# A change to a kernel

A Trainium2 kernel in Tile for eight cores. Each change is traced through the code before it is run; then its result is given, and at the end why.

## The inputs

From the reference program:

~~~python
D_MODEL = 1024
BATCH = 1
SEQ = 512
DEPTH = 2
CHUNK = 64
Q_BLOCK = 128
HEAD_DIM = 64
N_HEADS_DIFF = 4
DIFF_V_DIM = 2 * HEAD_DIM
N_HEADS_SB = 8
N_HEADS_FOX = 8
W_DIFF = N_HEADS_DIFF * DIFF_V_DIM
W_SB = N_HEADS_SB * HEAD_DIM
W_FOX = N_HEADS_FOX * HEAD_DIM
D_MIX = W_DIFF + W_SB + W_FOX
ROT_DIM = HEAD_DIM // 4
ROPE_THETA = 500000.0
NORM_EPS = 1e-6
IN_SPLITS = [W_DIFF, W_DIFF, W_DIFF, W_DIFF,
             W_SB, W_SB, W_SB, W_SB,
             W_FOX, W_FOX, W_FOX, W_FOX,
             N_HEADS_FOX]
D_IN = sum(IN_SPLITS)
kernel_name = "hybrid_diff_stickbreak_fox_block"
_drawn_inputs = setup_float32
def setup_float32(seed: int = 0) -> dict:
    key = jax.random.key(0)
    ks = jax.random.split(key, 8)
    x = jax.random.normal(ks[0], (BATCH, SEQ, D_MODEL), jnp.float32)
    w_in = jax.random.normal(ks[1], (DEPTH, D_MODEL, D_IN), jnp.float32) * D_MODEL ** -0.5
    forget_bias = jax.random.uniform(ks[2], (DEPTH, N_HEADS_FOX), jnp.float32, minval=1.0, maxval=4.0)
    diff_lambda = 0.1 * jax.random.normal(ks[3], (DEPTH, 4, HEAD_DIM), jnp.float32)
    diff_subln = 1.0 + 0.02 * jax.random.normal(ks[4], (DEPTH, DIFF_V_DIM), jnp.float32)
    w_out = jax.random.normal(ks[5], (DEPTH, D_MIX, D_MODEL), jnp.float32) * D_MIX ** -0.5
    pre_norm = 1.0 + 0.02 * jax.random.normal(ks[6], (DEPTH, D_MODEL), jnp.float32)
    post_norm = 1.0 + 0.02 * jax.random.normal(ks[7], (DEPTH, D_MODEL), jnp.float32)
    return {"x": x, "w_in": w_in, "forget_bias": forget_bias, "diff_lambda": diff_lambda,
            "diff_subln": diff_subln, "w_out": w_out, "pre_norm": pre_norm, "post_norm": post_norm}
def setup_float32(seed=0):
    import zlib
    import numpy as np
    out = dict(_drawn_inputs(seed))
    spreads = {}
    factors = {'diff_subln': 10.127}
    for name, (base, spread) in spreads.items():
        noise = np.random.default_rng([zlib.crc32(name.encode()), seed]).standard_normal(out[name].shape)
        drawn = base * np.exp(spread * noise) if base else spread * noise
        out[name] = __import__('jax').numpy.asarray(drawn.astype(out[name].dtype))
    for name, factor in factors.items():
        out[name] = (out[name] * factor).astype(out[name].dtype)
    return out
def setup_inputs():
    return {k: jnp.asarray(v).astype(jnp.bfloat16) for k, v in setup_float32(0).items()}
~~~

## The kernel

This version passes the check below.

~~~python
import math
from contextlib import ExitStack
import ml_dtypes
import numpy as np
import concourse.bass as bass
from concourse import mybir
from concourse.replica_groups import get_cc_xor_peer_info
AF = mybir.ActivationFunctionType
OP = mybir.AluOpType
BF = mybir.dt.bfloat16
F32 = mybir.dt.float32
X = mybir.AxisListType.X
G8 = [list(range(8))]
EPS = 1e-6
NEG = -1e30
BIG = 1e18
def input_shard_spec():
    return {}
def _bank(parts):
    off, o = {}, 0
    for name, a in parts:
        off[name] = (o, a.shape[1])
        o += a.shape[1]
    return off, np.concatenate([a for _, a in parts], axis=1).astype(ml_dtypes.bfloat16)
def _consts():
    p = np.arange(128)[:, None]
    f = np.arange(128)[None, :]
    masks = [
        ("cmask", np.where(f > p, NEG, 0.0)),
        ("dmask", np.where((p < 64) & (f[:, 64:] >= 64), NEG, 0.0)),
        ("smask", np.where(p >= f, NEG, 0.0)),
        ("ltri", np.where(p >= f, -1.0, 0.0)),
        ("tri", np.where(p <= f, 1.0, 0.0)),
    ]
    inv = 500000.0 ** (-np.arange(0, 16, 2, dtype=np.float64) / 16)
    ang = np.arange(512)[None, :] * inv[:, None]
    rope = np.zeros((2, 16, 2, 512))
    for b, s in ((0, 0.125), (1, 1.0)):
        for d in (0, 8):
            rope[b, d:d + 8, 0] = np.cos(ang) * s
            rope[b, d:d + 8, 1] = np.sin(ang) * (-s if d == 0 else s)
    return _bank(masks) + (rope.astype(ml_dtypes.bfloat16),)
def kernel(tc, ins, outs):
    nc = tc.nc
    x, w_in, w_out = ins["x"][0], ins["w_in"], ins["w_out"]
    out = outs[0][0]
    COFF, cdata, rdata = _consts()
    cdram = nc.inline_tensor(cdata, name="cbank")
    roped = nc.inline_tensor(rdata.reshape(32, 1024), name="ropebank")
    eyed = nc.inline_tensor(np.eye(128).astype(ml_dtypes.bfloat16), name="eyebank")
    pp = np.arange(128)
    paird = nc.inline_tensor(np.where(pp[:, None] % 64 == pp[None, :] % 64, 1.0 / 1024, 0.0).astype(np.float32),
                             name="pairbank")
    comp = np.zeros((8, 128, 2), np.float32)
    for r in range(8):
        comp[r, :, 0] = 1.0 if r % 2 == 0 else 0.0
        comp[r, :, 1] = 0.0 if r % 2 == 0 else -1.0
    compd = nc.inline_tensor(comp, name="compbank")
    nc.scalar.preload_act_table_set("natural_log_exp_and_others")
    with ExitStack() as es:
        cp = es.enter_context(tc.sbuf_pool(name="const", bufs=1))
        wp = es.enter_context(tc.sbuf_pool(name="w", bufs=1))
        ap_ = es.enter_context(tc.sbuf_pool(name="act", bufs=1))
        wk = es.enter_context(tc.sbuf_pool(name="work", bufs=1))
        sm = es.enter_context(tc.sbuf_pool(name="small", bufs=4))
        pR = es.enter_context(tc.psum_pool(name="pR", bufs=2))
        pS = es.enter_context(tc.psum_pool(name="pS", bufs=3))
        pZ = es.enter_context(tc.psum_pool(name="pZ", bufs=3))
        def rbank():
            return pR.tile([128, 512], F32, name="r")
        def sbank():
            return pS.tile([128, 512], F32, name="s")
        def zbank():
            return pZ.tile([128, 512], F32, name="z")
        gains = [cp.tile([128, 2, 512], BF, name=f"gain{i}") for i in range(2)]
        gpre = [gains[0][:, l, :] for l in range(2)]
        gpost = [gains[1][:, l, :] for l in range(2)]
        def by_half(ap):
            return ap.rearrange("o (h c) -> h o c", h=2).to_broadcast([2, 64, 512])
        cb = cp.tile([128, cdata.shape[1]], BF, name="cb")
        triones = cp.tile([128, 512], BF, name="triones")
        pairf = cp.tile([128, 128], F32, name="pairf")
        ident = cp.tile([128, 128], BF, name="ident")
        pid = nc.sync.partition_id()
        rope = cp.tile([128, 2, 512], BF, name="rope")
        gath = [cp.tile([128, 8, 256], BF, name=f"gath{i}") for i in range(2)]
        warmt = cp.tile([128, 512], BF, name="warmt")
        nc.gpsimd.memset(warmt[:], 0.0)
        nc.gpsimd.memset(rope[:, 1, :], 0.0)
        nc.gpsimd.memset(rope[0:64, 0, :], 0.125)
        nc.gpsimd.memset(rope[64:128, 0, :], 1.0)
        xo = cp.tile([128, 512], BF, name="xo")
        nc.sync.dma_start(out=xo[:], in_=x[bass.ds(pid * 64, 64), :].rearrange("t (h c) -> h t c", h=2))
        nc.scalar.dma_start(out=pairf[:], in_=paird[:, :])
        nc.scalar.dma_start(out=ident[:], in_=eyed[:, :])
        nc.sync.dma_start(out=gpre[0], in_=by_half(ins["pre_norm"][0:1, :]))
        lv = cp.tile([128, 2, 4, 64], BF, name="lv")
        nc.gpsimd.dma_start(
            out=lv[:].rearrange("p a b c -> p (a b c)"),
            in_=ins["diff_lambda"].rearrange("(o a) b c -> o (a b c)", o=1).to_broadcast([128, 512]))
        queue = []
        depths = [4]
        def ld(dst, src):
            depth = depths[0]
            d = nc.sync.dma_start(out=dst, in_=src)
            queue.append(d)
            if len(queue) > depth:
                tc.add_manual_dep(d.ins, queue[-1 - depth].ins.name,
                                  mybir.DependencyInfo(mybir.DependencyClass.Sync, mybir.DependencyReason.DATA),
                                  reason="keep the queue short")
        def C(name, a=0, b=None):
            o, n = COFF[name]
            return cb[:, o + a:o + (n if b is None else b)]
        W = []
        for l in range(2):
            W.append(dict(
                qk=[wp.tile([128, 8, 128], BF, name=f"wqk{l}{i}") for i in range(4)],
                v=wp.tile([128, 8, 257], BF, name=f"wv{l}"),
                ga=wp.tile([128, 8, 512], BF, name=f"wga{l}"),
                o=wp.tile([128, 12, 1024], BF, name=f"wo{l}"),
            ))
        def wr(l):
            return w_in[l].rearrange("(k p) n -> p k n", p=128)
        qbase = [(0, 512), (2048, 2560), (4096, 4608), (3584, 5632)]
        def load_T(l, T):
            for half in range(2):
                ld(W[l]["qk"][T][:, :, 64 * half:64 * half + 64], wr(l)[:, :, bass.ds(pid * 64 + qbase[T][half], 64)])
        def load_ff(l):
            with nc.allow_non_contiguous_dma(reason="one forget column"):
                ld(W[l]["v"][:, :, 256:257], wr(l)[:, :, bass.ds(pid + 6144, 1)])
        def load_v(l):
            v, s = W[l]["v"], wr(l)
            ld(v[:, :, 0:64], s[:, :, bass.ds(pid * 64 + 3072, 64)])
            ld(v[:, :, 128:256], s[:, :, bass.ds((pid // 2) * 128 + 1024, 128)])
            ld(v[:, :, 64:128], s[:, :, bass.ds(pid * 64 + 5120, 64)])
        def load_ga(l):
            for i in range(4):
                ld(W[l]["ga"][:, 2 * i:2 * i + 2, :], wr(l)[:, 2 * i:2 * i + 2, 1536:2048])
        def load_wo(l):
            for m in range(4):
                ld(W[l]["o"][:, m, :], w_out[l, 128 * m:128 * m + 128, :])
            for m in range(4):
                for i in range(2):
                    r0 = 512 + 512 * i + 128 * m
                    ld(W[l]["o"][64 * i:64 * i + 64, 4 + 2 * m:6 + 2 * m, :],
                       w_out[l, r0:r0 + 128, :].rearrange("(k p) n -> p k n", p=64))
        fb = cp.tile([128, 2], BF, name="fb")
        subl = cp.tile([128, 2], BF, name="subl")
        cmp_ = cp.tile([128, 2], F32, name="cmp")
        load_T(0, 0)
        load_T(0, 1)
        for b in range(2):
            nc.sync.dma_start(out=rope[64 * b:64 * b + 16, :, :],
                              in_=roped[16 * b:16 * b + 16, :].rearrange("p (a c) -> p a c", a=2))
        with nc.allow_non_contiguous_dma(reason="small columns"):
            nc.sync.dma_start(out=cmp_[:], in_=compd[bass.ds(pid, 1), :, :].rearrange("o p c -> (o p) c"))
            nc.sync.dma_start(out=subl[:], in_=ins["diff_subln"].rearrange("l p -> p l"))
            nc.sync.dma_start(out=fb[:], in_=ins["forget_bias"][:, bass.ds(pid, 1)].rearrange("l o -> o l")
                              .to_broadcast([128, 2]))
        n0 = len(queue)
        depths[0] = 5
        load_T(0, 2)
        ld(cb[:], cdram[:, :])
        load_ff(0)
        load_v(0)
        behind_gather = queue[n0:]
        ld(triones[:, 0:128], cdram[:, COFF["tri"][0]:COFF["tri"][0] + 128])
        load_T(0, 3)
        load_ga(0)
        ld(gpre[1], by_half(ins["pre_norm"][1:2, :]))
        for l in range(2):
            ld(gpost[l], by_half(ins["post_norm"][l:l + 1, :]))
        load_wo(0)
        depths[0] = 3
        n0 = len(queue)
        load_T(1, 0)
        next_layer = queue[n0:]
        load_T(1, 1)
        load_ga(1)
        load_T(1, 2)
        n0 = len(queue)
        load_ff(1)
        load_v(1)
        behind_gather = [behind_gather, queue[n0:]]
        QS, KS = [ap_.tile([64, 512], BF, name=n) for n in ("QS", "KS")]
        QD, KD = [ap_.tile([128, 512], BF, name=n)[64:128, :] for n in ("QD", "KD")]
        QF, KF = [ap_.tile([64, 512], BF, name=n) for n in ("QF", "KF")]
        V = ap_.tile([128, 4, 256], BF, name="V")
        negone = cp.tile([128, 128], BF, name="negone")
        mean = cp.tile([128, 128], BF, name="mean")
        nc.gpsimd.memset(negone[:], -1.0)
        nc.gpsimd.memset(triones[:, 128:512], 1.0)
        nc.gpsimd.memset(mean[:], 1.0 / 128)
        epst = cp.tile([128, 1], F32, name="epst")
        nc.vector.memset(epst[:], EPS)
        tiny = cp.tile([128, 1], F32, name="tiny")
        nc.vector.memset(tiny[:], 2.0 ** -64)
        ln64 = cp.tile([128, 1], F32, name="ln64")
        nc.vector.memset(ln64[:], -64 * math.log(2.0))
        onet = cp.tile([128, 1], F32, name="onet")
        nc.vector.memset(onet[:], 1.0)
        lam = cp.tile([128, 2], F32, name="lam")
        coef = cp.tile([128, 2], F32, name="coef")
        sublf = cp.tile([128, 2], F32, name="sublf")
        lprod = cp.tile([128, 2, 2, 64], F32, name="lprod")
        lsum = cp.tile([128, 4], F32, name="lsum")
        lexp = cp.tile([128, 2, 2], F32, name="lexp")
        def small_setup():
            nc.vector.tensor_mul(lprod[:], lv[:, :, 0::2, :], lv[:, :, 1::2, :])
            nc.vector.tensor_reduce(lsum[:], lprod[:].rearrange("p a b c -> p (a b) c"), X, OP.add)
            nc.scalar.activation(lexp[:].rearrange("p a b -> p (a b)"), lsum[:], AF.Exp)
            nc.vector.tensor_sub(lam[:].unsqueeze(2), lexp[:, :, 0:1], lexp[:, :, 1:2])
            for l in range(2):
                li = 0.8 - 0.6 * math.exp(-0.3 * l)
                nc.vector.tensor_scalar(lam[:, l:l + 1], lam[:, l:l + 1], li, None, OP.add)
                nc.vector.tensor_scalar(coef[:, l:l + 1], lam[:, l:l + 1], cmp_[:, 1:2], cmp_[:, 0:1], OP.mult, OP.add)
                nc.vector.tensor_scalar(sublf[:, l:l + 1], subl[:, l:l + 1], 1.0 - li, None, OP.mult)
        xg = cp.tile([128, 512], F32, name="xg")
        def rsqrt_of(src, bias=None):
            lg = sm.tile([128, 1], F32, name="lg")
            nc.scalar.activation(lg[:], src, AF.Ln, bias=epst[:] if bias is None else bias)
            rs = sm.tile([128, 1], F32, name="rs")
            nc.scalar.activation(rs[:], lg[:], AF.Exp, scale=-0.5)
            return rs
        st = [cp.tile([128, 3, 4], F32, name=f"st{l}") for l in range(2)]
        nc.vector.memset(st[0][:, 1:3, 3:4], 0.0)
        def send_h(l, rs):
            h = wk.tile([128, 512], BF, name="h")
            hown = [wk.tile([128, 2, 2, 64], BF, name=f"hown{i}") for i in range(2)]
            hT = [ap_.tile([128, 4, 512], BF, name=f"hT{l}{i}") for i in range(2)]
            pts = []
            halves = [slice(256 * i, 256 * i + 256) for i in range(2)]
            if l == 1:
                for s in halves:
                    nc.vector.scalar_tensor_tensor(hp[:, s], ygg[:, s], r1[:], xg[:, s], OP.mult, OP.add)
            for i, s in enumerate(halves):
                if l == 0:
                    nc.vector.scalar_tensor_tensor(h[:, s], xo[:, s], rs[:], gpre[l][:, s], OP.mult, OP.mult)
                elif i == 0:
                    nc.vector.tensor_scalar(h[:, s], hp[:, s], rs[:], None, OP.mult)
                else:
                    nc.scalar.activation(h[:, s], hp[:, s], AF.Copy, scale=rs[:])
                ptf = rbank()
                pt = ptf[:].bitcast(BF)
                pts.append(pt)
                for c in range(2):
                    c0 = 256 * i + 128 * c
                    nc.tensor.transpose(pt[:, 128 * c:128 * c + 128], h[:, c0:c0 + 128], ident[:])
            nc.scalar.copy(hown[0][:].rearrange("p h c t -> p c h t"),
                           pts[0][:, 0:256].rearrange("p (c h t) -> p c h t", c=2, h=2))
            last = nc.vector.tensor_copy(hown[1][:].rearrange("p h c t -> p c h t"),
                           pts[1][:, 0:256].rearrange("p (c h t) -> p c h t", c=2, h=2))
            for d in behind_gather[l]:
                tc.add_manual_dep(d.ins, last.ins.name,
                                  mybir.DependencyInfo(mybir.DependencyClass.Sync, mybir.DependencyReason.DATA),
                                  reason="keep the gather's way free")
            if l == 0:
                small_setup()
            else:
                nc.vector.scalar_tensor_tensor(xn[:], yg[:], r1[:], xo[:], OP.mult, OP.add)
            wps = sbank() if l == 0 else None
            for _ in range(6 if l == 0 else 0):
                nc.tensor.matmul(wps[:], lhsT=warmt[:, 0:128], rhs=warmt[:], start=True, stop=True)
            with tc.collective(replica_groups=G8, shared_outs=[hT[0][:], hT[1][:]], sems=2) as cc:
                inc = [cc.remote_dma_broadcast_einops(hT[i][:], hown[i][:].rearrange("p h c t -> p (h c) t"),
                                                      remote_sem=cc.sems[i], repeat="R p k t -> S p k (R t)")
                       for i in range(2)]
                for i in range(2):
                    cc.wait_inc(cc.sems[i], inc[i], acquire=[hT[i][:]])
            order = []
            for i in range(2):
                for hf in range(2):
                    for c in range(2):
                        order.append((4 * hf + 2 * i + c, i, 2 * hf + c))
            return order, hT, hown
        by_hand = es.enter_context(ExitStack())
        by_hand.enter_context(tc.manual_schedule(engines={mybir.EngineType.PE, mybir.EngineType.Activation,
                                                          mybir.EngineType.DVE, mybir.EngineType.Pool}))
        wps = rbank()
        for _ in range(4):
            nc.tensor.matmul(wps[:], lhsT=warmt[:, 0:128], rhs=warmt[:], start=True, stop=True)
        junk = wk.tile([128, 512], BF, name="junk")
        nc.scalar.activation(junk[:], xo[:], AF.Square, accum_out=st[0][:, 0, 3:4])
        ps0 = rbank()
        nc.tensor.matmul(ps0[:, 0:1], lhsT=pairf[:], rhs=st[0][:, 0, 3:4], start=True, stop=True)
        for _ in range(3):
            nc.tensor.matmul(wps[:], lhsT=warmt[:, 0:128], rhs=warmt[:], start=True, stop=True)
        rs = rsqrt_of(ps0[:, 0:1])
        xcur = xo
        zloc = [(0, 0), (1, 0), (2, 0), (2, 256)]
        zw = [512, 384, 384]
        sloc = [(2, 256), (2, 0), (1, 0), (0, 0)]
        poff = [0, 128, 384, 768]
        for l in range(2):
            w = W[l]
            order, hT, hown = send_h(l, rs)
            def mm_h(ps_ap, T, oi):
                k, i, s = order[oi]
                return nc.tensor.matmul(ps_ap, lhsT=w["qk"][T][:, k, :], rhs=hT[i][:, s, :], start=(oi == 0),
                                        stop=(oi == 7))
            class Silu:
                def __init__(self, ps, n, tag, scale=None):
                    self.ps, self.scale = ps, scale
                    self.e = wk.tile([128, n], F32, name=f"ge{tag}")
                    self.out = wk.tile([128, n], BF if scale is None else F32, name=f"sg{tag}")
                    self.parts = [slice(0, n)]
                    for s_ in self.parts:
                        nc.scalar.activation(self.e[:, s_], ps[:, s_], AF.Exp, scale=-1.0)
                def sigmoid(self):
                    for s_ in self.parts:
                        nc.scalar.activation(self.e[:, s_], self.e[:, s_], AF.Ln, bias=tiny[:], scale=2.0 ** -64)
                    for s_ in self.parts:
                        nc.scalar.activation(self.e[:, s_], self.e[:, s_], AF.Exp, scale=-1.0, bias=ln64[:])
                def mul(self):
                    for s_ in self.parts:
                        if self.scale is None:
                            nc.vector.tensor_mul(self.out[:, s_], self.e[:, s_], self.ps[:, s_])
                        else:
                            nc.vector.scalar_tensor_tensor(self.out[:, s_], self.e[:, s_], self.scale,
                                                           self.ps[:, s_], OP.mult, OP.mult)
                    return self.out
            def warm(n, rhs):
                ps = sbank()
                for _ in range(n):
                    nc.tensor.matmul(ps[:], lhsT=ident[:], rhs=rhs, start=True, stop=True)
            def gate_mm():
                psg = zbank()
                for hh in range(4):
                    for oi, (k, i, s) in enumerate(order):
                        nc.tensor.matmul(psg[:, 64 * hh:64 * hh + 64], lhsT=w["ga"][:, k, 128 * hh:128 * hh + 128],
                                         rhs=hown[i][:, s // 2, s % 2, :], start=(oi == 0), stop=(oi == 7))
                return psg[:, 0:256]
            if l == 1:
                sga = Silu(gate_mm(), 256, "a", sublf[:, l:l + 1])
                warm(3, A[0][:])
                sga.sigmoid()
                sga.mul()
            p0, p1 = rbank(), rbank()
            for half in range(2):
                for ps, T in ((p0, 0), (p1, 1)):
                    for oi in range(4 * half, 4 * half + 4):
                        first_mm = mm_h(ps[:], T, oi)
            if l == 1:
                depths[0] = 3
                n0 = len(queue)
                load_T(1, 3)
                load_wo(1)
                for d in queue[n0:]:
                    tc.add_manual_dep(d.ins, first_mm.ins.name,
                                      mybir.DependencyInfo(mybir.DependencyClass.Sync, mybir.DependencyReason.DATA),
                                      reason="keep the gather's way free")
            R0 = wk.tile([128, 512], BF, name="R0")
            nc.scalar.copy(R0[:], p0[:])
            sh = wk.tile([128, 512], BF, name="ropesh")
            nc.vector.stream_shuffle(sh[:], R0[:], list(range(8, 16)) + list(range(0, 8)) + list(range(16, 32)))
            t1 = wk.tile([128, 512], BF, name="ropet1")
            nc.vector.tensor_mul(t1[:], R0[:], rope[:, 0, :])
            t2 = wk.tile([128, 512], BF, name="ropet2")
            nc.vector.tensor_mul(t2[:], sh[:], rope[:, 1, :])
            nc.vector.tensor_add(QD, t1[0:64, :], t2[0:64, :])
            nc.vector.tensor_add(KD, t1[64:128, :], t2[64:128, :])
            nc.scalar.activation(QS[:], p1[0:64, :], AF.Copy, scale=0.125)
            nc.scalar.copy(KS[:], p1[64:128, :])
            p2 = rbank()
            for oi in range(8):
                mm_h(p2[:], 2, oi)
            nc.scalar.activation(QF[:], p2[0:64, :], AF.Copy, scale=0.125)
            nc.scalar.copy(KF[:], p2[64:128, :])
            nu = sm.tile([128, 4], F32, name="nu")
            def vproj(t):
                ps = rbank()
                for oi, (k, i, s) in enumerate(order):
                    nc.tensor.matmul(ps[:, 0:257], lhsT=hT[i][:, s, 128 * t:128 * t + 128], rhs=w["v"][:, k, :],
                                     start=(oi == 0), stop=(oi == 7))
                return ps
            def v_ff(t, ps):
                nc.vector.tensor_scalar(nu[:, t:t + 1], ps[:, 256:257], fb[:, l:l + 1], -1.0, OP.add, OP.mult)
            def vevac(t, ps):
                if t < 2:
                    nc.scalar.copy(V[:, t, :], ps[:, 0:256])
                else:
                    nc.vector.tensor_copy(V[:, t, :], ps[:, 0:256])
            zb = [zbank() for _ in range(3)]
            def zap(j, q0=None):
                b, o = zloc[j]
                q0 = j * 128 if q0 is None else q0
                return zb[b][:, o + q0 - j * 128:o + 512 - j * 128]
            sp = [wk.tile([128, 512], BF, name=f"sp{b}") for b in range(3)]
            sbe = [wk.tile([128, 512], F32, name=f"sbe{b}") for b in range(3)]
            def spap(j, q0=None):
                b, o = zloc[j]
                q0 = j * 128 if q0 is None else q0
                return sp[b][:, o + q0 - j * 128:o + 512 - j * 128]
            def z_mm(j):
                nc.tensor.matmul(zap(j), lhsT=KS[:, 128 * j:128 * j + 128], rhs=QS[:, 128 * j:512],
                                 start=(j != 3), stop=True, skip_group_check=True)
            def z_mask():
                for j in (2, 3, 1, 0):
                    b, o = zloc[j]
                    nc.tensor.matmul(zb[b][:, o:o + 128], lhsT=ident[:], rhs=C("smask"), start=False, stop=True,
                                     skip_group_check=True)
            def z_exp(b):
                nc.scalar.activation(sbe[b][:, 0:zw[b]], zb[b][:, 0:zw[b]], AF.Exp)
            def z_min(b):
                nc.vector.tensor_scalar(sbe[b][:, 0:zw[b]], sbe[b][:, 0:zw[b]], BIG, None, OP.min)
            def z_ln(b):
                nc.scalar.activation(sbe[b][:, 0:zw[b]], sbe[b][:, 0:zw[b]], AF.Ln, bias=onet[:])
            def z_sp(b):
                nc.vector.tensor_max(sp[b][:, 0:zw[b]], zb[b][:, 0:zw[b]], sbe[b][:, 0:zw[b]])
            class Softmax:
                def __init__(self, Q, K, mask, coefc, tag):
                    self.Q, self.K, self.mask, self.coefc, self.tag = Q, K, mask, coefc, tag
                    self.sb = [sbank() for _ in range(3)]
                    self.P = wk.tile([128, 1280], BF, name=f"P{tag}")
                    self.nm = sm.tile([128, 4], F32, name=f"nm{tag}")
                    self.rsum = sm.tile([128, 4], F32, name=f"rsum{tag}")
                    self.rinv = sm.tile([128, 4], F32, name=f"rinv{tag}")
                    self.PT = [None] * 4
                def S(self, i):
                    b, o = sloc[i]
                    return self.sb[b][:, o:o + 128 * (i + 1)]
                def Pi(self, i):
                    return self.P[:, poff[i]:poff[i] + 128 * (i + 1)]
                def forget(self, i, f_):
                    S = self.S(i)
                    for b in range(i + 1):
                        lt = f_[:, b:b + 1].to_broadcast([128, 128])
                        nc.tensor.matmul(S[:, 128 * b:128 * (i + 1)], lhsT=lt, rhs=triones[:, 0:128 * (i + 1 - b)],
                                         start=False, stop=True, skip_group_check=True)
                def score(self, i):
                    nc.tensor.matmul(self.S(i), lhsT=self.Q[:, 128 * i:128 * i + 128],
                                     rhs=self.K[:, 0:128 * (i + 1)], start=(i != 0), stop=True,
                                     skip_group_check=True)
                def masks(self, ii=(3, 2, 1, 0)):
                    m = 128 if self.mask == "cmask" else 64
                    for i in ii:
                        S, n = self.S(i), 128 * (i + 1)
                        nc.tensor.matmul(S[:, n - m:n], lhsT=ident[:], rhs=C(self.mask), start=False, stop=True,
                                         skip_group_check=True)
                def max(self, i):
                    nc.vector.tensor_reduce(self.nm[:, i:i + 1], self.S(i), X, OP.max, negate=True)
                def exp(self, i):
                    nc.scalar.activation(self.Pi(i), self.S(i), AF.Exp, bias=self.nm[:, i:i + 1],
                                         accum_out=self.rsum[:, i:i + 1])
                def norm(self, i, eng=nc.vector):
                    nc.vector.reciprocal(self.rinv[:, i:i + 1], self.rsum[:, i:i + 1])
                    if self.coefc is None:
                        eng.tensor_scalar(self.Pi(i), self.Pi(i), self.rinv[:, i:i + 1], None, OP.mult)
                    else:
                        eng.tensor_scalar(self.Pi(i), self.Pi(i), self.rinv[:, i:i + 1], self.coefc, OP.mult, OP.mult)
                def transpose(self, js, bank):
                    ptf = bank()
                    pt = ptf[:].bitcast(BF)
                    n = sum(512 - 128 * j for j in js)
                    t = wk.tile([128, n], BF, name=f"PT{self.tag}{js[0]}")
                    o = 0
                    for j in js:
                        self.PT[j] = t[:, o:o + 512 - 128 * j]
                        for i in range(j, 4):
                            nc.tensor.transpose(pt[:, o:o + 128],
                                                self.P[:, poff[i] + 128 * j:poff[i] + 128 * j + 128], ident[:])
                            o += 128
                    return t, pt[:, 0:n]
            D = Softmax(QD, KD, "dmask", coef[:, l:l + 1], "d")
            for j, i in ((2, 1), (3, 0), (1, 2), (0, 3)):
                z_mm(j)
                D.score(i)
            z_mask()
            D.masks()
            for b in (2, 1, 0):
                z_exp(b)
            v0 = vproj(0)
            D.max(3)
            z_min(2)
            z_ln(2)
            z_min(1)
            v_ff(0, v0)
            vevac(0, v0)
            D.exp(3)
            v1 = vproj(1)
            z_ln(1)
            D.max(2)
            z_min(0)
            v_ff(1, v1)
            vevac(1, v1)
            D.exp(2)
            v2 = vproj(2)
            z_sp(2)
            z_ln(0)
            D.norm(3, nc.gpsimd)
            D.max(1)
            D.max(0)
            D.exp(1)
            D.norm(2, nc.gpsimd)
            v_ff(2, v2)
            vevac(2, v2)
            v3 = vproj(3)
            F = Softmax(QF, KF, "cmask", None, "f")
            for i in (3, 2, 1, 0):
                F.score(i)
            fe = sm.tile([128, 4], F32, name="fe")
            fs = sm.tile([128, 4], BF, name="fs")
            v_ff(3, v3)
            nc.scalar.activation(fe[:], nu[:], AF.Exp)
            D.exp(0)
            z_sp(1)
            nc.vector.tensor_scalar(fe[:], fe[:], BIG, None, OP.min)
            nc.scalar.activation(fe[:], fe[:], AF.Ln, bias=onet[:])
            D.norm(1, nc.gpsimd)
            D.norm(0, nc.gpsimd)
            if l == 0:
                nc.gpsimd.tensor_mul(xg[:], xo[:], gpre[1])
            nc.vector.tensor_max(fs[:], fe[:], nu[:])
            nc.scalar.copy(V[:, 3, :], v3[:, 0:256])
            z_sp(0)
            def z_cum(j):
                for jj in range(3, j - 1, -1):
                    lt = C("ltri") if jj == j else negone[:]
                    nc.tensor.matmul(zap(j, 128 * jj), lhsT=lt, rhs=spap(jj), start=False, stop=True,
                                     skip_group_check=True)
            z_cum(3)
            z_cum(2)
            for i in (3, 2, 1, 0):
                F.forget(i, fs)
                F.masks((i,))
            z_cum(1)
            td = [D.transpose((2, 3), rbank)]
            z_cum(0)
            A = [wk.tile([128, 512], BF, name=f"A{b}") for b in range(3)]
            def a_exp(b):
                nc.scalar.activation(A[b][:, 0:zw[b]], zb[b][:, 0:zw[b]], AF.Exp)
            p3 = rbank()
            for oi in range(8):
                mm_h(p3[:], 3, oi)
            td.append(D.transpose((0, 1), sbank))
            a_exp(2)
            F.max(3)
            F.exp(3)
            F.max(2)
            F.exp(2)
            F.max(1)
            F.max(0)
            a_exp(1)
            F.exp(1)
            F.exp(0)
            nc.vector.tensor_copy(td[0][0][:], td[0][1])
            a_exp(0)
            F.norm(3)
            F.norm(2)
            F.norm(1)
            F.norm(0)
            nc.vector.tensor_copy(td[1][0][:], td[1][1])
            sgs = Silu(p3[:], 512, "s")
            sgs.sigmoid()
            tf = [F.transpose((2, 3), zbank), F.transpose((0, 1), zbank)]
            nc.vector.tensor_copy(tf[0][0][:], tf[0][1])
            nc.vector.tensor_copy(tf[1][0][:], tf[1][1])
            po = rbank()
            for j in range(4):
                nc.tensor.matmul(po[:, 128 * j:512], lhsT=V[:, j, 128:256], rhs=D.PT[j], start=(j == 0), stop=True,
                                 skip_group_check=True)
            py = sbank()
            for j in range(4):
                b, o = zloc[j]
                nc.tensor.matmul(py[0:64, 128 * j:512], lhsT=V[:, j, 0:64], rhs=A[b][:, o:o + 512 - 128 * j],
                                 start=(j == 0), stop=(j == 3), skip_group_check=True, tile_position=(0, 0))
                nc.tensor.matmul(py[64:128, 128 * j:512], lhsT=V[:, j, 64:128], rhs=F.PT[j],
                                 start=(j == 0), stop=(j == 3), skip_group_check=True, tile_position=(0, 64))
            if l == 0:
                sga_ps = gate_mm()
            else:
                for g in gath:
                    nc.gpsimd.memset(g[:], 0.0)
            warm(3 if l == 0 else 5, A[0][:])
            od = wk.tile([128, 512], BF, name="od")
            nc.scalar.copy(od[:], po[:])
            sgs.mul()
            yb = wk.tile([128, 512], BF, name="yb")
            ylast = nc.vector.tensor_mul(yb[:], py[:], sgs.out[:])
            if l == 0:
                tc.add_manual_dep(next_layer[0].ins, ylast.ins.name,
                                  mybir.DependencyInfo(mybir.DependencyClass.Sync, mybir.DependencyReason.DATA),
                                  reason="keep the exchange's way free")
            orecv = wk.tile([128, 8, 64], BF, name="orecv")
            yrecv = wk.tile([128, 8, 64], BF, name="yrecv")
            with tc.collective(replica_groups=G8, shared_outs=[orecv[:], yrecv[:]], sems=2) as cc:
                pairs = [(orecv, od), (yrecv, yb)]
                incs = [cc.remote_dma_broadcast_einops(dst[:], src[:].rearrange("p (s t) -> p s t", s=8),
                                                       remote_sem=cc.sems[i], rearrange="R p S t -> S p R t")
                        for i, (dst, src) in enumerate(pairs)]
                for i, (dst, _) in enumerate(pairs):
                    cc.wait_inc(cc.sems[i], incs[i], acquire=[dst[:]])
            if l == 0:
                sga = Silu(sga_ps, 256, "a", sublf[:, l:l + 1])
                sga.sigmoid()
            o4 = orecv[:].rearrange("p (h c) t -> p h c t", c=2)
            oc = wk.tile([128, 256], F32, name="oc")
            nc.vector.tensor_add(oc[:].rearrange("p (h t) -> p h t", h=4), o4[:, :, 0, :], o4[:, :, 1, :])
            osq = wk.tile([128, 256], BF, name="osq")
            nc.vector.tensor_mul(osq[:], oc[:], oc[:])
            pm = sbank()
            nc.tensor.matmul(pm[:, 0:256], lhsT=mean[:], rhs=osq[:], start=True, stop=True)
            if l == 0:
                sga.mul()
            lg = wk.tile([128, 256], F32, name="dlg")
            nc.scalar.activation(lg[:], pm[:, 0:256], AF.Ln, bias=epst[:])
            nc.scalar.activation(lg[:], lg[:], AF.Exp, scale=-0.5)
            nc.vector.tensor_mul(oc[:], oc[:], sga.out[:])
            ya = wk.tile([128, 4, 64], BF, name="ya")
            nc.vector.tensor_mul(ya[:].rearrange("p h t -> p (h t)"), oc[:], lg[:])
            pyo = [rbank(), rbank(), sbank()]
            yg = wk.tile([128, 512], F32, name="yg")
            pst = sbank()
            cuts = ((0, 224), (224, 192), (416, 96))
            def out_mm(i, kks):
                c0_, n_ = cuts[i]
                for kk in kks:
                    lt = ya[:, kk, :] if kk < 4 else yrecv[:, kk - 4, :]
                    for hf in range(2):
                        c0 = 512 * hf + c0_
                        nc.tensor.matmul(pyo[i][64 * hf:64 * hf + 64, 0:n_], lhsT=lt,
                                         rhs=w["o"][:, kk, c0:c0 + n_], start=(kk == 4), stop=(kk == 3),
                                         tile_position=(0, 64 * hf))
            ks = list(range(4, 12)) + list(range(4))
            out_mm(0, ks[0:8])
            out_mm(1, ks[0:8])
            out_mm(0, ks[8:12])
            out_mm(1, ks[8:12])
            out_mm(2, ks)
            junk2 = wk.tile([128, 512], BF, name="junk2")
            junk3 = wk.tile([128, 512], BF, name="junk3")
            sl = [slice(c, c + n_) for c, n_ in cuts]
            def post(i):
                y = pyo[i][:, 0:cuts[i][1]]
                if l == 0:
                    nc.vector.tensor_mul(yg[:, sl[i]], y, gpost[l][:, sl[i]])
                nc.scalar.activation(junk[:, sl[i]], y, AF.Square, accum_out=st[l][:, i, 0:1])
                if l == 1:
                    nc.vector.tensor_mul(yg[:, sl[i]], y, gpost[l][:, sl[i]])
            def moment1(i):
                if l == 0:
                    nc.vector.scalar_tensor_tensor(junk3[:, sl[i]], yg[:, sl[i]], 2.0, xo[:, sl[i]], OP.mult,
                                                   OP.mult, accum_out=st[l][:, i, 1:2])
            def moment2(i):
                if l == 0 and i < 2:
                    nc.scalar.activation(junk2[:, sl[i]], yg[:, sl[i]], AF.Square, accum_out=st[l][:, i, 2:3])
                elif l == 0:
                    nc.vector.scalar_tensor_tensor(junk3[:, sl[i]], yg[:, sl[i]], 1.0, yg[:, sl[i]], OP.mult,
                                                   OP.mult, accum_out=st[l][:, i, 2:3])
            post(0)
            post(1)
            moment1(0)
            moment2(0)
            moment2(1)
            post(2)
            for i in (1, 2):
                moment1(i)
            moment2(2)
            if l == 0:
                hp = wk.tile([128, 512], F32, name="hp")
                ygg = wk.tile([128, 512], F32, name="ygg")
                nc.vector.tensor_mul(ygg[:], yg[:], gpre[1])
            n = 4 if l == 0 else 1
            for i in range(3):
                nc.tensor.matmul(pst[:, 0:n], lhsT=pairf[:], rhs=st[l][:, i, 0:n], start=(i == 0), stop=(i == 2))
            if l == 0:
                warm(6, A[0][:])
            mq = sm.tile([128, 4], F32, name="mq")
            nc.vector.tensor_copy(mq[:, 0:n], pst[:, 0:n])
            lgy = sm.tile([128, 1], F32, name="lg")
            nc.scalar.activation(lgy[:], mq[:, 0:1], AF.Ln, bias=epst[:])
            r1 = sm.tile([128, 1], F32, name="rs")
            nc.scalar.activation(r1[:], lgy[:], AF.Exp, scale=-0.5)
            if l == 0:
                xn = wk.tile([128, 512], F32, name="xn0")
                ms = sm.tile([128, 4], F32, name="ms")
                nc.vector.tensor_scalar(ms[:, 2:3], mq[:, 3:4], -1.0, None, OP.mult)
                nc.vector.tensor_scalar(ms[:, 3:4], mq[:, 3:4], EPS, None, OP.add)
                nc.vector.scalar_tensor_tensor(ms[:, 0:1], mq[:, 2:3], r1[:], mq[:, 1:2], OP.mult, OP.add)
                nc.vector.scalar_tensor_tensor(ms[:, 1:2], ms[:, 0:1], r1[:], ms[:, 2:3], OP.mult, OP.max)
                rs = rsqrt_of(ms[:, 1:2], ms[:, 3:4])
                xcur = xn
        xl = [wk.tile([128, 256], BF, name=f"xl{i}") for i in range(2)]
        for i in range(2):
            s = slice(256 * i, 256 * i + 256)
            nc.vector.scalar_tensor_tensor(xl[i][:], yg[:, s], r1[:], xcur[:, s], OP.mult, OP.add)
        by_hand.close()
        parts = [(i, hf) for i in range(2) for hf in range(2)]
        with tc.collective(replica_groups=G8, shared_outs=[g[:] for g in gath], sems=4) as cc:
            for arm in tc.SwitchCoreId([mybir.EngineType.Pool]):
                rank = arm.logical % 8
                to = [get_cc_xor_peer_info(arm.logical - rank + q, q, node_id_4=arm.node_id_4) for q in range(8)]
                me = to[rank]
                for n, (i, hf) in enumerate(parts):
                    p = slice(64 * hf, 64 * hf + 64)
                    cc.remote_dma(gath[i][p, rank, :], xl[i][p, :], remote_sem=cc.sems[n], pid=me.peer_pid,
                                  routing_id=me.peer_routing_id, dma_engine_mask=me.peer_dma_mask)
                if rank == 0:
                    for n, (i, hf) in enumerate(parts):
                        cc.wait_inc(cc.sems[n], sum(t.peer_dma_mask.bit_count() for t in to),
                                    acquire=[gath[i][64 * hf:64 * hf + 64]])
        for i in range(2):
            for hf in range(2):
                c0 = 512 * hf + 256 * i
                eng = nc.sync if hf == 0 else nc.scalar
                eng.dma_start(out=out[:, c0:c0 + 256].rearrange("(r t) c -> t r c", r=8),
                              in_=gath[i][64 * hf:64 * hf + 64, :, :])
~~~

## The check

Each version is built for the chip and then run in the instruction-level simulator with its race detector on. The run must end, and the outputs must be finite and agree with the reference within bounds. A version can fail by a data race, a semaphore race, a deadlock, NaN or inf, wrong values, a read of memory that it has not written, or a refusal by the build. The simulator fills memory that was never written with NaN and refuses most reads of bytes that still belong to an earlier tile. Tile gives a tile its slot at its first write; tiles of one tag take their slots in the order in which the code first writes them, while other ready work may be reordered; a deadlock over slots is found when the kernel is built.

## Change 1, to the kernel above

~~~diff
--- before.py
+++ after.py
@@ -138,12 +138,12 @@
                 ld(W[l]["ga"][:, 2 * i:2 * i + 2, :], wr(l)[:, 2 * i:2 * i + 2, 1536:2048])
         def load_wo(l):
             for m in range(4):
-                ld(W[l]["o"][:, m, :], w_out[l, 128 * m:128 * m + 128, :])
-            for m in range(4):
                 for i in range(2):
                     r0 = 512 + 512 * i + 128 * m
                     ld(W[l]["o"][64 * i:64 * i + 64, 4 + 2 * m:6 + 2 * m, :],
                        w_out[l, r0:r0 + 128, :].rearrange("(k p) n -> p k n", p=64))
+            for m in range(4):
+                ld(W[l]["o"][:, m, :], w_out[l, 128 * m:128 * m + 128, :])
         fb = cp.tile([128, 2], BF, name="fb")
         subl = cp.tile([128, 2], BF, name="subl")
         cmp_ = cp.tile([128, 2], F32, name="cmp")
@@ -172,9 +172,8 @@
             ld(gpost[l], by_half(ins["post_norm"][l:l + 1, :]))
         load_wo(0)
         depths[0] = 3
-        n0 = len(queue)
+        next_layer = queue[-1:]
         load_T(1, 0)
-        next_layer = queue[n0:]
         load_T(1, 1)
         load_ga(1)
         load_T(1, 2)
@@ -226,30 +225,27 @@
         nc.vector.memset(st[0][:, 1:3, 3:4], 0.0)
         def send_h(l, rs):
             h = wk.tile([128, 512], BF, name="h")
-            hown = [wk.tile([128, 2, 2, 64], BF, name=f"hown{i}") for i in range(2)]
-            hT = [ap_.tile([128, 4, 512], BF, name=f"hT{l}{i}") for i in range(2)]
-            pts = []
+            slots = (2, 2, 4)
+            hown = [wk.tile([128, n, 64], BF, name=f"hown{i}") for i, n in enumerate(slots)]
+            hT = [ap_.tile([128, n, 512], BF, name=f"hT{l}{i}") for i, n in enumerate(slots)]
             halves = [slice(256 * i, 256 * i + 256) for i in range(2)]
             if l == 1:
-                for s in halves:
-                    nc.vector.scalar_tensor_tensor(hp[:, s], ygg[:, s], r1[:], xg[:, s], OP.mult, OP.add)
+                for s, eng in zip(halves, (nc.vector, nc.gpsimd)):
+                    eng.scalar_tensor_tensor(hp[:, s], ygg[:, s], r1[:], xg[:, s], OP.mult, OP.add)
+            banks = [rbank(), rbank(), sbank()]
+            pts = [b[:].bitcast(BF) for b in banks]
             for i, s in enumerate(halves):
                 if l == 0:
                     nc.vector.scalar_tensor_tensor(h[:, s], xo[:, s], rs[:], gpre[l][:, s], OP.mult, OP.mult)
-                elif i == 0:
+                else:
                     nc.vector.tensor_scalar(h[:, s], hp[:, s], rs[:], None, OP.mult)
-                else:
-                    nc.scalar.activation(h[:, s], hp[:, s], AF.Copy, scale=rs[:])
-                ptf = rbank()
-                pt = ptf[:].bitcast(BF)
-                pts.append(pt)
                 for c in range(2):
                     c0 = 256 * i + 128 * c
-                    nc.tensor.transpose(pt[:, 128 * c:128 * c + 128], h[:, c0:c0 + 128], ident[:])
-            nc.scalar.copy(hown[0][:].rearrange("p h c t -> p c h t"),
-                           pts[0][:, 0:256].rearrange("p (c h t) -> p c h t", c=2, h=2))
-            last = nc.vector.tensor_copy(hown[1][:].rearrange("p h c t -> p c h t"),
-                           pts[1][:, 0:256].rearrange("p (c h t) -> p c h t", c=2, h=2))
+                    dst = pts[c][:, 0:128] if i == 0 else pts[2][:, 128 * c:128 * c + 128]
+                    nc.tensor.transpose(dst, h[:, c0:c0 + 128], ident[:])
+            for i in range(2):
+                nc.scalar.copy(hown[i][:].rearrange("p h t -> p (h t)"), pts[i][:, 0:128])
+            last = nc.vector.tensor_copy(hown[2][:].rearrange("p k t -> p (k t)"), pts[2][:, 0:256])
             for d in behind_gather[l]:
                 tc.add_manual_dep(d.ins, last.ins.name,
                                   mybir.DependencyInfo(mybir.DependencyClass.Sync, mybir.DependencyReason.DATA),
@@ -261,17 +257,12 @@
             wps = sbank() if l == 0 else None
             for _ in range(6 if l == 0 else 0):
                 nc.tensor.matmul(wps[:], lhsT=warmt[:, 0:128], rhs=warmt[:], start=True, stop=True)
-            with tc.collective(replica_groups=G8, shared_outs=[hT[0][:], hT[1][:]], sems=2) as cc:
-                inc = [cc.remote_dma_broadcast_einops(hT[i][:], hown[i][:].rearrange("p h c t -> p (h c) t"),
-                                                      remote_sem=cc.sems[i], repeat="R p k t -> S p k (R t)")
-                       for i in range(2)]
-                for i in range(2):
+            with tc.collective(replica_groups=G8, shared_outs=[t[:] for t in hT], sems=3) as cc:
+                inc = [cc.remote_dma_broadcast_einops(hT[i][:], hown[i][:], remote_sem=cc.sems[i],
+                                                      repeat="R p k t -> S p k (R t)") for i in range(3)]
+                for i in range(3):
                     cc.wait_inc(cc.sems[i], inc[i], acquire=[hT[i][:]])
-            order = []
-            for i in range(2):
-                for hf in range(2):
-                    for c in range(2):
-                        order.append((4 * hf + 2 * i + c, i, 2 * hf + c))
+            order = [(0, 0, 0), (4, 0, 1), (1, 1, 0), (5, 1, 1), (2, 2, 0), (6, 2, 1), (3, 2, 2), (7, 2, 3)]
             return order, hT, hown
         by_hand = es.enter_context(ExitStack())
         by_hand.enter_context(tc.manual_schedule(engines={mybir.EngineType.PE, mybir.EngineType.Activation,
@@ -328,7 +319,7 @@
                 for hh in range(4):
                     for oi, (k, i, s) in enumerate(order):
                         nc.tensor.matmul(psg[:, 64 * hh:64 * hh + 64], lhsT=w["ga"][:, k, 128 * hh:128 * hh + 128],
-                                         rhs=hown[i][:, s // 2, s % 2, :], start=(oi == 0), stop=(oi == 7))
+                                         rhs=hown[i][:, s, :], start=(oi == 0), stop=(oi == 7))
                 return psg[:, 0:256]
             if l == 1:
                 sga = Silu(gate_mm(), 256, "a", sublf[:, l:l + 1])
@@ -336,9 +327,9 @@
                 sga.sigmoid()
                 sga.mul()
             p0, p1 = rbank(), rbank()
-            for half in range(2):
+            for piece in (range(0, 2), range(2, 4), range(4, 8)):
                 for ps, T in ((p0, 0), (p1, 1)):
-                    for oi in range(4 * half, 4 * half + 4):
+                    for oi in piece:
                         first_mm = mm_h(ps[:], T, oi)
             if l == 1:
                 depths[0] = 3
@@ -642,9 +633,10 @@
                     nc.vector.scalar_tensor_tensor(junk3[:, sl[i]], yg[:, sl[i]], 2.0, xo[:, sl[i]], OP.mult,
                                                    OP.mult, accum_out=st[l][:, i, 1:2])
             def moment2(i):
-                if l == 0 and i < 2:
-                    nc.scalar.activation(junk2[:, sl[i]], yg[:, sl[i]], AF.Square, accum_out=st[l][:, i, 2:3])
-                elif l == 0:
+                if l == 0:
+                    if i < 2:
+                        nc.scalar.activation(junk2[:, sl[i]], yg[:, sl[i]], AF.Square, accum_out=st[l][:, i, 2:3])
+                        return
                     nc.vector.scalar_tensor_tensor(junk3[:, sl[i]], yg[:, sl[i]], 1.0, yg[:, sl[i]], OP.mult,
                                                    OP.mult, accum_out=st[l][:, i, 2:3])
             post(0)
@@ -665,20 +657,19 @@
                 nc.tensor.matmul(pst[:, 0:n], lhsT=pairf[:], rhs=st[l][:, i, 0:n], start=(i == 0), stop=(i == 2))
             if l == 0:
                 warm(6, A[0][:])
-            mq = sm.tile([128, 4], F32, name="mq")
-            nc.vector.tensor_copy(mq[:, 0:n], pst[:, 0:n])
             lgy = sm.tile([128, 1], F32, name="lg")
-            nc.scalar.activation(lgy[:], mq[:, 0:1], AF.Ln, bias=epst[:])
+            nc.scalar.activation(lgy[:], pst[:, 0:1], AF.Ln, bias=epst[:])
+            if l == 0:
+                mq = sm.tile([128, 4], F32, name="mq")
+                nc.scalar.copy(mq[:], pst[:, 0:4])
             r1 = sm.tile([128, 1], F32, name="rs")
             nc.scalar.activation(r1[:], lgy[:], AF.Exp, scale=-0.5)
             if l == 0:
                 xn = wk.tile([128, 512], F32, name="xn0")
-                ms = sm.tile([128, 4], F32, name="ms")
-                nc.vector.tensor_scalar(ms[:, 2:3], mq[:, 3:4], -1.0, None, OP.mult)
-                nc.vector.tensor_scalar(ms[:, 3:4], mq[:, 3:4], EPS, None, OP.add)
-                nc.vector.scalar_tensor_tensor(ms[:, 0:1], mq[:, 2:3], r1[:], mq[:, 1:2], OP.mult, OP.add)
-                nc.vector.scalar_tensor_tensor(ms[:, 1:2], ms[:, 0:1], r1[:], ms[:, 2:3], OP.mult, OP.max)
-                rs = rsqrt_of(ms[:, 1:2], ms[:, 3:4])
+                ms = sm.tile([128, 2], F32, name="ms")
+                nc.scalar.activation(ms[:, 0:1], mq[:, 2:3], AF.Identity, scale=r1[:], bias=mq[:, 1:2])
+                nc.scalar.activation(ms[:, 1:2], ms[:, 0:1], AF.Relu, scale=r1[:], bias=mq[:, 3:4])
+                rs = rsqrt_of(ms[:, 1:2])
                 xcur = xn
         xl = [wk.tile([128, 256], BF, name=f"xl{i}") for i in range(2)]
         for i in range(2):
~~~

### Trace

1. Inventory, in the diff's order.
 - `load_wo`: the order of the twelve loads changes; the slices do not.
 - `next_layer`: now the last load of `load_wo(0)` instead of the loads of `load_T(1, 0)`.
 - `send_h`: three `hown` and three `hT` tiles with 2, 2 and 4 slots. Half of `hp` goes to GpSimd and the second half of `h` to VectorE. Transposes go to two `r` banks and one `s` bank, and three copies follow.
 - Collective: `sems=3`, three broadcasts, three waits.
 - `order`: a literal list. `gate_mm` indexes `hown[i][:, s, :]`.
 - `p0`/`p1`: pieces 0-1, 2-3, 4-7.
 - `moment2`: restructured.
 - Tail: `Ln` reads `pst` directly. `mq` exists only at l=0 and is copied by ScalarE. `ms` becomes `[128, 2]`, and Identity and Relu replace four VectorE operations.

2. `load_wo`. The first loop now gives for m=0: rows 512 to 639 into `o[0:64, 4:6]`, rows 1024 to 1151 into `o[64:128, 4:6]`. For m=3 the rows are 896 and 1408, into slots 10:12. The second loop fills slots 0 to 3. All of 0 to 11 are still written once, before `out_mm`, with unchanged contents.

3. `next_layer`. After `load_wo(0)`, `queue[-1:]` is the load of `o[:, 3, :]`, say entry n-1. Later `tc.add_manual_dep(next_layer[0].ins, ylast.ins.name, ...)` makes it wait for `ylast`. Can this form a cycle? `ylast` needs `py` and `sgs.out`, hence `V`, `A`, `F.PT` and `p3`. These come from `load_T(0, 0..3)`, `load_ff(0)`, `load_v(0)`, `cb` and `triones`, all queued earlier. `load_ga(0)` and the gains, needed by `gate_mm` and `h`, are earlier too. The only layer-0 reader of `o[:, 3, :]` is `out_mm` with kk=3, after `ylast`.

4. What lies behind the delayed load? With `depths[0] = 3`, entry n depends on n-3, n+1 on n-2, and n+2 on n-1. So the two halves of `load_T(1, 0)` lose their direct wait and may start early. They write `wqk10`, a separate tile in `wp` that nothing in layer 0 uses. From n+2 on, everything waits through n-1 for `ylast`. All of those are layer-1 weights. The l=1 `behind_gather` loads wait for `last` of layer 1, and `load_T(1, 3)` and `load_wo(1)` wait for `first_mm`. Neither point needs a load behind itself: `gate_mm` at l=1 needs `load_ga(1)`, and `p0`, `p1` need `load_T(1, 0)` and `load_T(1, 1)`, all queued before `load_ff(1)`. No cycle.

5. `send_h` indices. `xo` has partition 64h+t and column c, for channel 512h+c. Transposing columns c0 to c0+127 puts channel 512h+c0+p at partition p, column 64h+t. Hence k = 4h + c0/128.
 - i=0, c=0: bank 0, `hown[0]` slot h, k = 0, 4. The list has `(0, 0, 0), (4, 0, 1)`.
 - i=0, c=1: bank 1, k = 1, 5: `(1, 1, 0), (5, 1, 1)`.
 - i=1: bank 2 columns 128c+64h+t, flattened slot 2c+h, k = 4h+2+c: slots 0 to 3 give 2, 6, 3, 7. The list has exactly this.
 Copies: `hown[i]` flattened is 2×64 = 128 columns against `pts[i][:, 0:128]`, and `hown[2]` is 256 against 256. Sizes agree.

6. The collective. `hown[i][:]` is already `p k t`, and `repeat="R p k t -> S p k (R t)"` gives [128, n, 8×64 = 512], the shape of `hT[i]`. `cc.sems[0]` to `cc.sems[2]` each carry one broadcast and one wait for `inc[i]`, with `acquire` on its own tile. No two transfers share a semaphore. The last collective already uses `sems=4`, so three are available.

7. PSUM slots, tag `r`. At l=0: `wps`, `ps0`, then `banks[0]`, `banks[1]`. `wps` is finished in PE order, and `ps0` is released by the `Ln` in `rsqrt_of`, which precedes `h`. At l=1 the predecessors are `pyo[0]` and `pyo[1]`, released by `post(0)` and `post(1)`. Next come `p0` and `p1`, which need the two copies of `hown[0]` and `hown[1]`; those stand earlier on ScalarE. It turns.

8. Tag `s`, three slots. At l=0: `banks[2]`, `wps`, then the D banks; `banks[2]` is freed by `last`. At the layer boundary the order is `pm`, `pyo[2]`, `pst`, `warm(6)`, `banks[2]`. `banks[2]` takes the place of `pyo[2]`, whose readers in `post(2)` precede it. `warm(3)` then takes the place of `pst`, read by `Ln` and by the `mq` copy, both before. The six-matmul `wps` at l=0 takes a free slot. No wait points forward.

9. PSUM conflicts and bits. PE writes bank 2 while ScalarE may copy from banks 0 or 1: different banks. The two transposes into bank 2 are both PE, and VectorE reads after them by Tile's dependency. The PSUM page of the Trainium skill says a 2-byte transpose overwrites and never accumulates; the runs of 128 are even and begin on 4-byte boundaries (columns 0 and 128), so each element lands where it is addressed.

10. The new GpSimd access: `eng.scalar_tensor_tensor(hp[:, s], ygg[:, s], r1[:], xg[:, s], OP.mult, OP.add)`. All operands are SBUF; the ban on PSUM for GpSimd does not apply. `ygg` comes from VectorE, `r1` from ScalarE, `xg` from GpSimd at l=0: three writers before the first read, each a tile dependency. The two engines write disjoint halves of `hp`, and `h[:, 256:512]` on VectorE reads the GpSimd half through a tracked dependency. Is the instruction itself accepted there? The Trainium skill does not say for this form. GpSimd already runs `tensor_scalar` with a pointer scalar and `tensor_mul` here, so its parts are in use, but this remains open as a build risk.

11. `gate_mm`: `hown[2][:, s, :]` with s up to 3 is within 4 slots, and `hown[0]`, `hown[1]` see s up to 1. At l=1 the rewrite of `hown` waits for `gate_mm` of l=0, earlier on PE.

12. Pieces: oi 0-1, 2-3, 4-7 cover 0 to 7 for both banks. `start` at 0 and `stop` at 7 stay, each group in its own bank. Interleaving two banks clears nothing of the other.

13. `moment2`: at l=0, i<2 uses ScalarE and returns, and i=2 uses VectorE. At l=1 nothing runs. Same behaviour.

14. Tail. At l=1 only column 0 of `pst` is written (`n = 1`) and only `pst[:, 0:1]` is read; the `mq` copy of 0:4 is at l=0 with `n = 4`. Columns 1, 2 of `st[0]` are filled by the moments, and column 3 by the first Square plus the memset zeros.
 Old value: max(ms0·r1, -m3) + (m3 + EPS). New: Relu(ms0·r1 + m3), then `Ln` with `epst`. These are equal up to rounding. `ms[:, 0:1]` = m2·r1 + m1 as before. Scale and bias are `[128, 1]` SBUF operands, which the ScalarE page of the Trainium skill allows, and it lists relu and identity among the functions in every set. Same-engine reads of `ms` and `r1` are ordered by Tile's semaphores.

15. Space: `hT` keeps 8 slots in total per layer and `hown` keeps 8×64 elements. `ms` shrinks. No growth.

16. Weighing. Indices, slots, semaphores and arithmetic all close. The riskiest new access is the GpSimd half of `hp`; its bytes are ordered by the tracked read in `nc.vector.tensor_scalar(h[:, s], hp[:, s], rs[:], ...)`. The residual doubt is a refusal by the build of that instruction. The forecast is a pass.

Verdict before the run: it passes the check (chance of passing: 81 in 100).

### Result

The version was refused by the build.

~~~text
ValueError: I-768: Engine Pool is invalid for TensorScalarPtr instruction. Must be DVE. A scalar_tensor_tensor runs only on the Vector engine (DVE), and the compiler refuses the program. Use nc.vector.scalar_tensor_tensor
~~~

## Trying a fix

Step 10 left this open as its build risk. The refused Pool instruction is `eng.scalar_tensor_tensor(hp[:, s], ...)` with `eng` equal to `nc.gpsimd`; the form runs only on DVE. A multiply and an add, in kinds GpSimd accepts, keep that half there; every other printed call names `nc.vector`.

~~~diff
--- before.py
+++ after.py
@@ -231,6 +231,8 @@
             halves = [slice(256 * i, 256 * i + 256) for i in range(2)]
             if l == 1:
-                for s, eng in zip(halves, (nc.vector, nc.gpsimd)):
-                    eng.scalar_tensor_tensor(hp[:, s], ygg[:, s], r1[:], xg[:, s], OP.mult, OP.add)
+                a, b = halves
+                nc.vector.scalar_tensor_tensor(hp[:, a], ygg[:, a], r1[:], xg[:, a], OP.mult, OP.add)
+                nc.gpsimd.tensor_scalar(hp[:, b], ygg[:, b], r1[:], None, OP.mult)
+                nc.gpsimd.tensor_add(hp[:, b], hp[:, b], xg[:, b])
             banks = [rbank(), rbank(), sbank()]
             pts = [b[:].bitcast(BF) for b in banks]
~~~

GpSimd already runs `tensor_scalar` with a pointer scalar and `tensor_mul` on SBUF tiles, so the multiply and the add should build. The product is stored in F32 in `hp` before `xg` is added, which changes at most rounding. Both instructions cover the same partitions, and Tile orders the pair. No tile or slot is added. The remaining risk is a later fault that the refusal hid, such as one in the new load order or the ScalarE tail. Chance of passing: 86 in 100.

The patched version passed the check.

The run confirms, in the check and not on a chip, that the multiply and the add both build on Pool, `tensor_add` included, which no printed line had issued there, and that the values stay within bounds. The patch cures the fault and keeps the GpSimd half of `hp`. It gives up the single instruction: the product now passes through `hp` in F32. No other printed place needs mending.

## Why change 1 failed

The rule comes from the build's message: Pool does not take a `scalar_tensor_tensor`, whatever its operands. Their shapes, memories and ordering play no part. Before the change, `for s in halves:` issued both halves with `nc.vector.scalar_tensor_tensor(...)`, so the form never reached GpSimd. Splitting it into a `tensor_scalar` and a `tensor_add` leaves two instructions that the build accepts there.

On a chip. The build refuses this version, so no program exists and nothing reaches a chip.

The trace in hindsight. Step 10 reached the line and asked the right question: "Is the instruction itself accepted there?" It then leaned on "its parts are in use", meaning that GpSimd already runs `tensor_scalar` and `tensor_mul`. Legality belongs to the whole instruction, so accepted parts show nothing about it. They do suggest a repair, and the patched version uses the parts as separate instructions. Step 16 kept the refusal as a residual doubt and forecast a pass.

The printed passing kernel offered a hint, though no proof: every `scalar_tensor_tensor` in it is issued on `nc.vector`, while the GpSimd work that it names consists of `memset`, `tensor_scalar`, `tensor_mul` and DMA. The change was therefore the first use of that instruction on Pool, and the operand checks in step 10 could not settle it.

Step 4 misread the chain of loads. The old dependency was added to `next_layer[0]` alone, so only the first half of `load_T(1, 0)` lost a direct wait, not both. With a depth of 3, entries n+3 and n+4 depend on n and n+1, so by these dependencies the chain through n-1 reaches n+2, n+5 and every third load after, not everything from n+2 on. The loads it does hold are still layer-1 weights, so the finding of no cycle stands, and the patched version's pass agrees with it.

To carry over. When a change moves a `scalar_tensor_tensor` to GpSimd, check the instruction as a whole for that engine: legal SBUF operands and a legal `tensor_scalar` or `tensor_mul` there do not make it legal.
